# A change to a kernel

A Trainium2 kernel in Tile for eight cores. Each change is traced through the code before it is run; then its result is given, and at the end why.

## The inputs

From the reference program:

~~~python
D_MODEL = 1024
BATCH = 1
SEQ = 512
DEPTH = 1
MIX_WIDTH = D_MODEL
FOURIER_WIDTH = MIX_WIDTH // 2
N_FOURIER_GROUPS = 4
FOURIER_GROUP = FOURIER_WIDTH // N_FOURIER_GROUPS
N_DIFF_HEADS = 4
DIFF_V_DIM = (MIX_WIDTH - FOURIER_WIDTH) // N_DIFF_HEADS
DIFF_QK_DIM = DIFF_V_DIM // 2
Q_WIDTH = N_DIFF_HEADS * 2 * DIFF_QK_DIM
V_WIDTH = N_DIFF_HEADS * DIFF_V_DIM
IN_COLS = FOURIER_WIDTH + 2 * Q_WIDTH + V_WIDTH
Q_BLOCK = 128
N_BUCKETS = 32
MAX_DISTANCE = 128
N_EXPERTS = 32
TOP_K = 4
D_FF = D_MODEL
SWIGLU_ALPHA = 1.702
SWIGLU_LIMIT = 7.0
MOE_BLOCK = 128
EPS = 1e-6
kernel_name = "hybrid_fourier_diffattn_moe_block"
_drawn_inputs = setup_float32
def setup_float32(seed: int = 0) -> dict:
    key = jax.random.key(0)
    ks = jax.random.split(key, 24)
    f32 = jnp.float32
    L, D = DEPTH, D_MODEL
    nrm = lambda k, shape, s: jax.random.normal(k, shape, f32) * s
    return {
        "x": nrm(ks[0], (BATCH, SEQ, D), 1.0),
        "c": nrm(ks[1], (BATCH, D), 1.0),
        "w_ada": nrm(ks[2], (L, D, 6 * D), D ** -0.5),
        "b_ada": nrm(ks[3], (L, 6 * D), 0.1),
        "g_mix": 1.0 + nrm(ks[4], (L, D), 0.05),
        "w_in": nrm(ks[5], (L, D, IN_COLS), D ** -0.5),
        "w_fourier": nrm(ks[6], (L, N_FOURIER_GROUPS, FOURIER_GROUP, FOURIER_GROUP), FOURIER_GROUP ** -0.5),
        "q_norm_g": 1.0 + nrm(ks[7], (L, DIFF_QK_DIM), 0.05),
        "k_norm_g": 1.0 + nrm(ks[8], (L, DIFF_QK_DIM), 0.05),
        "lambda_q1": nrm(ks[9], (L, DIFF_QK_DIM), 0.1),
        "lambda_k1": nrm(ks[10], (L, DIFF_QK_DIM), 0.1),
        "lambda_q2": nrm(ks[11], (L, DIFF_QK_DIM), 0.1),
        "lambda_k2": nrm(ks[12], (L, DIFF_QK_DIM), 0.1),
        "g_subln": 1.0 + nrm(ks[13], (L, DIFF_V_DIM), 0.05),
        "w_out": nrm(ks[14], (L, MIX_WIDTH, D), MIX_WIDTH ** -0.5),
        "rel_bias": nrm(ks[15], (N_BUCKETS, N_DIFF_HEADS), 0.5),
        "g_ffn": 1.0 + nrm(ks[16], (L, D), 0.05),
        "w_router": nrm(ks[17], (L, D, N_EXPERTS), D ** -0.5),
        "b_router": nrm(ks[18], (L, N_EXPERTS), 0.01),
        "w1": nrm(ks[19], (L, N_EXPERTS, D, 2 * D_FF), D ** -0.5),
        "b1": nrm(ks[20], (L, N_EXPERTS, 2 * D_FF), 0.02),
        "w2": nrm(ks[21], (L, N_EXPERTS, D_FF, D), D_FF ** -0.5),
        "b2": nrm(ks[22], (L, N_EXPERTS, D), 0.02),
    }
def setup_float32(seed=0):
    import zlib
    import numpy as np
    out = dict(_drawn_inputs(seed))
    spreads = {}
    factors = {'q_norm_g': 4.398,
     'k_norm_g': 4.345,
     'lambda_q1': 24.9,
     'lambda_k1': 31.008,
     'lambda_k2': 33.04,
     'b_router': 3.31,
     'b1': 6.949,
     'b2': 8.0,
     'lambda_q2': 8.0}
    for name, (base, spread) in spreads.items():
        noise = np.random.default_rng([zlib.crc32(name.encode()), seed]).standard_normal(out[name].shape)
        drawn = base * np.exp(spread * noise) if base else spread * noise
        out[name] = __import__('jax').numpy.asarray(drawn.astype(out[name].dtype))
    for name, factor in factors.items():
        out[name] = (out[name] * factor).astype(out[name].dtype)
    return out
def setup_inputs():
    return {k: jnp.asarray(v).astype(jnp.bfloat16) for k, v in setup_float32(0).items()}
~~~

## The kernel

This version passes the check below. Parts that the changes do not touch are left out, as marked.

~~~python
import math
import ml_dtypes
import numpy as np
import concourse.bass as bass
from concourse import mybir
BF = mybir.dt.bfloat16
F32 = mybir.dt.float32
F32R = mybir.dt.float32r
I32 = mybir.dt.int32
ALU = mybir.AluOpType
ACTF = mybir.ActivationFunctionType
AX = mybir.AxisListType
# ... lines 13 to 15 left out
NBF = ml_dtypes.bfloat16
# ... lines 17 to 21 left out
def _bucket(rel):
    nb, max_exact = 16, 8
    n = np.abs(rel)
    nf = np.maximum(n, 1).astype(np.float32)
    lg = np.log(nf / np.float32(max_exact)).astype(np.float32)
    large = max_exact + (lg / np.float32(math.log(128 / max_exact)) * np.float32(nb - max_exact)).astype(np.int32)
    large = np.minimum(large, nb - 1)
    return np.where(rel > 0, nb, 0) + np.where(n < max_exact, n, large)
def _consts():
    i = np.arange(128)
    ident = np.eye(128)
    flip = ident[::-1]
    upper = (i[:, None] < i[None, :]).astype(np.float32)
    ones = np.ones((128, 128))
    iota = np.broadcast_to(i[None, :], (128, 128))
    th = 2 * np.pi * np.outer(i, i) / 128
    cc = np.cos(th) / math.sqrt(128)
    sc = -np.sin(th) / math.sqrt(128)
    fold = (i[:, None] % 64 == i[None, :] % 64)
    blk = (i[:, None] // 64 == i[None, :] // 64) / 64.0
    tab = np.stack([ident, flip, upper, ones, iota, cc, sc, fold, blk], 1).astype(NBF)
    t = np.arange(512)
    ts = 2 * np.pi * (np.outer(t, t) % 512) / 512
    dft = np.stack([np.cos(ts), np.sin(ts)], 1) / math.sqrt(512)
    rel = np.arange(1024) - 511
    b = _bucket(rel)
    oh = np.zeros((32, 1024), np.float32)
# ... lines 49 to 55 stand in the diff
    asg[:, 32:40] = np.arange(8) / 1024
    asg[:, 40:56] = e.reshape(8, 4)[:, 2:4].reshape(16)
    return tab, dft.astype(NBF), oh.astype(NBF), poh, sel, asg
def kernel(tc, ins, outs):
    nc = tc.nc
    V, A, P, T, SP = nc.vector, nc.scalar, nc.gpsimd, nc.tensor, nc.sync
    tab_np, dft_np, oh_np, poh_np, sel_np, asg_np = _consts()
    c_tab = nc.inline_tensor(tab_np, "c_tab")
    c_dft = nc.inline_tensor(dft_np, "c_dft")
# ... lines 65 to 70 left out
    x, c, w_ada = ins["x"], ins["c"], ins["w_ada"]
    pid = nc.partition_id()
    hd = pid // 2
    half = pid % 2
    ET = mybir.EngineType
    big = tc.alloc_tile_pool(name="big", bufs=1)
    cp = tc.alloc_tile_pool(name="cp", bufs=1)
    ps = tc.alloc_tile_pool(name="ps", bufs=8, space=bass.MemoryType.PSUM)
    def bank(shape, dt=F32, name="b"):
        return ps.tile(shape, dt, name=name, tag="b")
    IDB_t = cp.tile([128, 128], BF, name="idb")
    IDB = IDB_t[:]
    tab = cp.tile([128, 8, 128], BF, name="tab")
    FLIP, UPP, ONB, IOTA, CC, SC, FOLDB, BLKB = (tab[:, j, :] for j in range(8))
# ... lines 85 to 92 stand in the diff
    wrm = cp.tile([128, 128], BF, name="wrm")
    def warm(n):
        wp = bank([128, 128], name="wp")
        for i_ in range(4 * n):
            T.matmul(wp[:], wrm[:], wrm[:], start=True, stop=True)
    KB = 1024
    W1OFF = (0, 48 * KB, 96 * KB)
    W2OFF = (32 * KB, 80 * KB, 128 * KB)
    queue = []
    def at_off(shape, dt, name, kb):
        return big.tile(shape, dt, name=name, offset=kb * KB)
    def ld(out, in_):
        i = SP.dma_start(out=out, in_=in_)
        queue.append(i)
        if len(queue) > LIM:
            tc.add_manual_dep(i.ins, queue[-1 - LIM].ins.name, mybir.DependencyInfo(mybir.DependencyClass.Sync, mybir.DependencyReason.DATA), reason="bound the queue")
        return i
# ... lines 110 to 116 stand in the diff
    def load_w2(eidx, slot):
        w2t = big.tile([128, 8, 1024], BF, name="w2t", offset=W2OFF[slot])
        src2 = ins["w2"][0, bass.ds(eidx, 1)].rearrange("o (k p) f -> p (o k) f", p=128)
        for k in range(0, 8, 2):
# ... lines 121 to 129 stand in the diff
        A.preload_act_table_set("natural_log_exp_and_others")
        c_sb = fp.tile([128, 8], BF, name="c_sb")
        SP.dma_start(out=c_sb[:], in_=c.rearrange("o (p k) -> p (o k)", k=8))
        SP.dma_start(out=IDB, in_=c_tab[:, 0, :])
        wad1 = at_off([128, 8, 256], BF, "wad1", 136)
        wsrc = w_ada[0].rearrange("(p k) f -> p k f", k=8)
        for k in range(0, 8, 4):
            ld(wad1[:, k:k + 4, :], wsrc[:, k:k + 4, bass.ds(pid * 256, 256)])
        xs = at_off([128, 4, 1024], BF, "xs", 112)
        for t in range(4):
            base = (256 - half * 256 if t >= 2 else half * 256) + (t % 2) * 128
            ld(xs[:, t, :], x[0, bass.ds(base, 128), :])
        vrow = fp.tile([67, 128], BF, name="vrow")
        P.dma_start(out=vrow[0:48, :], in_=ins["b_ada"][0].rearrange("(k p) -> k p", p=128))
        P.dma_start(out=vrow[48:56, :], in_=ins["g_mix"][0].rearrange("(k p) -> k p", p=128))
        P.dma_start(out=vrow[56:64, :], in_=ins["g_ffn"][0].rearrange("(k p) -> k p", p=128))
        for j, nm in ((64, "q_norm_g"), (65, "k_norm_g")):
            P.dma_start(out=vrow[j:j + 1, :].rearrange("o (m e) -> o m e", m=2), in_=ins[nm][:, :].unsqueeze(1).broadcast_to([1, 2, 64]))
        P.dma_start(out=vrow[66:67, :], in_=ins["g_subln"][:, :])
        rb = fp.tile([32, 1], BF, name="rb")
        ohs = fp.tile([32, 1024], BF, name="ohs")
        wqb = at_off([128, 8, 4, 128], BF, "wqb", 120)
        wis = ins["w_in"][0].rearrange("(k p) (ty g e) -> p k ty g e", p=128, ty=4, g=4)
        for ty in (2, 1, 3, 0):
            if ty == 1:
                SP.dma_start(out=tab[:], in_=c_tab[:, 1:9, :])
                SP.dma_start(out=rb[:], in_=ins["rel_bias"][:, :])
                SP.dma_start(out=ohs[:], in_=c_oh[:])
            ld(wqb[:, :, ty, :], wis[:, :, ty, bass.ds(hd, 1), :].rearrange("p k o e -> p k (o e)"))
# ... lines 159 to 161 left out
        SP.dma_start(out=wf[:], in_=ins["w_fourier"][0, 0])
        lamv = fp.tile([128, 4, 64], BF, name="lamv")
        for j, nm in enumerate(("lambda_q1", "lambda_k1", "lambda_q2", "lambda_k2")):
            SP.dma_start(out=lamv[:, j, :], in_=ins[nm][:, :].broadcast_to([128, 64]))
        wad2 = fp.tile([128, 8, 512], BF, name="wad2")
        for k in range(0, 8, 2):
            ld(wad2[:, k:k + 2, :], wsrc[:, k:k + 2, bass.ds(2048 + pid * 512, 512)])
        bsl = fp.tile([4, 128], BF, name="bsl")
        SP.dma_start(out=bsl[:], in_=ins["b_ada"][0, bass.ds(2048 + pid * 512, 512)].rearrange("(k p) -> k p", p=128))
        dft = at_off([128, 4, 2, 256], BF, "dft", 140)
        for t in range(4):
            base = (256 - half * 256 if t >= 2 else half * 256) + (t % 2) * 128
            ld(dft[:, t], c_dft[bass.ds(base, 128), :, bass.ds(half * 256, 256)])
        wo = at_off([128, 8, 1024], BF, "wo", 48)
        wos = ins["w_out"][0].rearrange("(k p) d -> p k d", p=128)
        for k in range(8):
            ld(wo[:, k, :], wos[:, k, :])
        wrb = fp.tile([128, 8, 32], BF, name="wrb")
        SP.dma_start(out=wrb[:], in_=ins["w_router"][0].rearrange("(k p) e -> p k e", p=128))
        brb = fp.tile([1, 32], BF, name="brb")
        SP.dma_start(out=brb[:], in_=ins["b_router"][:, :])
        SP.dma_start(out=poh[:], in_=c_pid[bass.ds(pid, 1)].rearrange("o p k -> p (o k)"))
        xo = fp.tile([128, 512], BF, name="xo")
        for dh in range(2):
            for hf in range(2):
                SP.dma_start(out=xo[dh * 64 + hf * 32:dh * 64 + hf * 32 + 32, :], in_=x[0, bass.ds(pid * 32 + hf * 256, 32), dh * 512:(dh + 1) * 512])
        gfb = fp.tile([128, 512], BF, name="gfb")
        for dh in range(2):
# ... lines 190 to 197 stand in the diff
        V.memset(wrm[:], 0.0)
        warm(9)
        V.memset(epsc[:], EPS)
        e2t = fp.tile([2, 128], F32, name="e2t")
        V.memset(e2t[:], EPS)
        V.memset(e2t[0:1, :], 0.0)
        epsr = fp.tile([2, 128], F32R, name="epsr")
        V.tensor_copy(epsr[:], e2t[:])
        onf = fp.tile([1, 128], F32, name="onf")
# ... lines 207 to 212 left out
        A.activation(cf[:], c_sb[:], ACTF.Exp, scale=-1.0)
        V.tensor_scalar(cf[:], cf[:], 1.0, None, ALU.add)
        V.reciprocal(cf[:], cf[:])
        V.tensor_tensor(cf[:], cf[:], c_sb[:], ALU.mult)
        chl = fp.tile([128, 8, 2], BF, name="chl")
        V.tensor_copy(chl[:, :, 0], cf[:])
        V.tensor_tensor(chl[:, :, 1], cf[:], chl[:, :, 0], ALU.subtract)
        def mod_part(wt, nch, name):
            mp = bank([128, nch, 2], name=name)
            for j in range(nch):
                for k in range(8):
                    T.matmul(mp[:, j, :], wt[:, k, j * 128:(j + 1) * 128], chl[:, k, :], start=k == 0, stop=k == 7)
            mine = fp.tile([128, nch], F32, name=name + "m")
            V.tensor_reduce(mine[:], mp[:], AX.X, ALU.add)
# ... lines 227 to 229 left out
        with tc.collective(replica_groups=G8, shared_outs=[mall1[:]], sems=1) as cc:
            n = cc.remote_dma_broadcast_einops(mall1[:], m1[:], remote_sem=cc.sems[0], repeat="R p f -> S p R f")
            cc.wait_inc(cc.sems[0], n, acquire=[mall1[:]])
        ssq = fp.tile([128, 4], F32, name="ssq")
        junk = at_off([128, 2, 1024], BF, "junk", 128)
        V.scalar_tensor_tensor(junk[:, 1, :], xs[:, 0, :], 1.0, xs[:, 0, :], ALU.mult, ALU.mult, accum_out=ssq[:, 0:1])
        for t in range(1, 4):
            A.activation(junk[:, 0, :], xs[:, t, :], ACTF.Square, accum_out=ssq[:, t:t + 1])
        vps = bank([128, 67], BF, name="vps")
        T.transpose(vps[:], vrow[:], IDB[0:67, 0:67])
        xTp = [bank([128, 2, 512], BF, name="xp") for _ in range(4)]
        for t in range(4):
            for k in range(8):
                T.transpose(xTp[k // 2][:, k % 2, t * 128:(t + 1) * 128], xs[:, t, k * 128:(k + 1) * 128], IDB)
# ... lines 244 to 246 left out
        V.tensor_tensor(modT[:], mall1[:].rearrange("p r j -> p (r j)"), vecT[:, 0:16], ALU.add)
        acol = fp.tile([128, 8], F32, name="acol")
        V.scalar_tensor_tensor(acol[:], modT[:, 8:16], 1.0, vecT[:, 48:56], ALU.add, ALU.mult)
# ... lines 250 to 252 left out
        V.tensor_scalar(vecT[:, 64:65], vecT[:, 64:65], 0.125, None, ALU.mult)
        V.tensor_scalar(vecT[:, 66:67], vecT[:, 66:67], 0.8, None, ALU.mult)
        xa = at_off([128, 8, 512], F32R, "xa", 96)
        wq = at_off([128, 8, 4, 128], F32R, "wq", 80)
        warm(5)
        P.tensor_copy(wq[:, 0:4, 2, :], wqb[:, 0:4, 2, :])
        P.tensor_copy(wq[:, 4:8, 2, :], wqb[:, 4:8, 2, :])
        for k in range(8):
            if k in (1, 3, 5):
                A.activation(xa[:, k, :], xTp[k // 2][:, k % 2, :], ACTF.Copy, scale=acol[:, k:k + 1])
            else:
                V.tensor_scalar(xa[:, k, :], xTp[k // 2][:, k % 2, :], acol[:, k:k + 1], None, ALU.mult)
        A.copy(wq[:, :, 1, :], wqb[:, :, 1, :])
        P.tensor_copy(wq[:, :, 3, :], wqb[:, :, 3, :])
        P.tensor_copy(wq[:, :, 0, :], wqb[:, :, 0, :])
# ... lines 268 to 270 left out
        A.activation(lnv[:], ssq[:], ACTF.Ln, scale=1.0 / 1024, bias=epsc[:])
        A.activation(rinv[:], lnv[:], ACTF.Exp, scale=-0.5)
        A.activation(rv[:, :, 0], lnv[:], ACTF.Exp, scale=0.5)
        V.tensor_scalar(rv[:, :, 1], ssq[:], 1.0 / 1024, EPS, ALU.mult, ALU.add)
# ... lines 275 to 278 left out
        V.tensor_copy(idr[:], IDB)
# ... lines 280 to 304 left out
        P.dma_start(out=line_d[:].rearrange("(o n) -> o n", o=1), in_=lsb[:])
# ... lines 306 to 405 left out
        def four1():
            for tt in range(2):
# ... lines 408 to 411 left out
                for j in range(2):
# ... lines 413 to 415 left out
                    else:
                        A.activation(v12[:, t, :], fpz[:, j, :], ACTF.Copy, scale=rinv[:, t:t + 1])
        def four2():
            yfp = bank([128, 256], name="yfp")
# ... lines 420 to 422 left out
            A.copy(mixT[:, 0, :], yfp[:])
# ... lines 424 to 436 left out
        mrp = bank([4, 128], name="mrp")
        T.transpose(mrp[:], m2_[:], IDF)
        mrow = fp.tile([4, 128], F32, name="mrow")
        V.tensor_tensor(mrow[:], mrp[:], bsl[:], ALU.add)
        with tc.collective(replica_groups=G8, shared_outs=[mod_d[:]], sems=1) as cc:
            n = cc.remote_dma_broadcast_einops(mod_d[:], mrow[:], remote_sem=cc.sems[0], repeat="R p f -> S (R p) f")
            cc.wait_inc(cc.sems[0], n, acquire=[mod_d[:]])
        modB = at_off([128, 3, 512], F32, "modB", 122)
        msrc = mod_d[:].rearrange("(v h q) p -> h v (q p)", v=4, h=2)
        for dh in range(2):
            P.dma_start(out=modB[dh * 64:(dh + 1) * 64], in_=msrc[dh:dh + 1, 0:3, :].broadcast_to([64, 3, 512]))
        wrr = fp.tile([128, 8, 32], F32R, name="wrr")
        P.tensor_copy(wrr[:], wrb[:])
        brr = fp.tile([1, 32], F32R, name="brr")
        P.tensor_copy(brr[:], brb[:])
        a2b = at_off([128, 512], F32, "a2b", 132)
        P.tensor_scalar(modB[:, 2, :], modB[:, 2, :], 1.0, None, ALU.add)
        P.tensor_tensor(a2b[:], modB[:, 2, :], gfb[:], ALU.mult)
# ... lines 455 to 457 left out
        V.tensor_scalar(lamc[:], rs[:].rearrange("p (i m) -> p i m", m=2)[:, :, 1], lam[:], None, ALU.mult)
        V.tensor_scalar(rs[:], rs[:], linv[:], None, ALU.mult)
# ... lines 460 to 463 left out
        for i in range(2):
            V.tensor_scalar(ot[:, i, :], op[:, 2 * i + 1, :], lamc[:, i:i + 1], None, ALU.mult)
            V.scalar_tensor_tensor(osb[:, i, :], op[:, 2 * i, :], rs[:, 2 * i:2 * i + 1], ot[:, i, :], ALU.mult, ALU.subtract)
            A.activation(ot[:, i, :], osb[:, i, :], ACTF.Square, accum_out=oss[:, i:i + 1])
        A.activation(oss[:], oss[:], ACTF.Ln, scale=1.0 / 128, bias=epsl[:])
        A.activation(oss[:], oss[:], ACTF.Exp, scale=-0.5)
        otp = bank([128, 2, 128], BF, name="otp")
        for i in range(2):
            V.tensor_scalar(onb[:, i, :], osb[:, i, :], oss[:, i:i + 1], None, ALU.mult)
            T.transpose(otp[:, i, :], onb[:, i, :], IDB)
        V.tensor_scalar(mixT[:, 1, :], otp[:].rearrange("p a b -> p (a b)"), vecT[:, 66:67], None, ALU.mult)
        mx = fp.tile([128, 2, 8, 32], BF, name="mx")
        with tc.collective(replica_groups=G8, shared_outs=[mx[:]], sems=1) as cc:
            n = cc.remote_dma_broadcast_einops(mx[:], mixT[:], remote_sem=cc.sems[0], rearrange="R p c (S t) -> S p c R t")
            cc.wait_inc(cc.sems[0], n, acquire=[mx[:]])
        xm = bank([128, 512], name="xm")
        for ck in range(8):
            cs, h = ck // 4, ck % 4
            for dh in range(2):
                T.matmul(xm[dh * 64:(dh + 1) * 64, :], mx[:, cs, 2 * h:2 * h + 2, :].rearrange("p a b -> p (a b)"), wo[:, cs * 4 + h, dh * 512:(dh + 1) * 512], start=ck == 0, stop=ck == 7)
        warm(8)
        V.tensor_tensor(x2[:], xm[:], modB[:, 0, :], ALU.mult)
        V.tensor_tensor(x2[:], x2[:], xo[:], ALU.add)
        sqj = fp.tile([128, 512], BF, name="sqj")
        sq1 = fp.tile([128, 1], F32, name="sq1")
        A.activation(sqj[:], x2[:], ACTF.Square, accum_out=sq1[:])
        fo = bank([128, 1], name="fo")
        T.matmul(fo[:], FOLD, sq1[:], start=True, stop=True)
        warm(10)
        ri2 = fp.tile([128, 1], F32, name="ri2")
        A.activation(ri2[:], fo[:], ACTF.Ln, scale=1.0 / 1024, bias=epsc[:])
        A.activation(ri2[:], ri2[:], ACTF.Exp, scale=-0.5)
        h2f = at_off([128, 512], F32, "h2f", 130)
# ... lines 497 to 502 stand in the diff
        h2T = at_off([128, 4, 128], F32R, "h2T", 134)
        A.copy(h2T[:], hT[:])
        lgp = bank([64, 32], name="lgp")
        for k in range(8):
            T.matmul(lgp[:], h2T[:, k % 4, (k // 4) * 64:(k // 4) * 64 + 64], wrr[:, k, :], start=k == 0, stop=False)
        T.matmul(lgp[:], onr[0:1, 0:64], brr[:], start=False, stop=True)
        warm(16)
        lg = fp.tile([64, 32], F32, name="lg")
# ... lines 511 to 514 left out
        V.tensor_scalar(ntop[:], top[:, 0:1], -1.0, None, ALU.mult)
        ex = fp.tile([64, 32], F32, name="ex")
        A.activation(ex[:], lg[:], ACTF.Exp, bias=ntop[:])
        A.preload_act_table_set("sigmoid_and_others")
        exm = fp.tile([64, 32], F32, name="exm")
        gs = fp.tile([64, 1], F32, name="gs")
        V.scalar_tensor_tensor(exm[:], lg[:], top[:, 3:4], ex[:], ALU.is_ge, ALU.mult, accum_out=gs[:])
        V.reciprocal(gs[:], gs[:])
        V.tensor_scalar(gate[:], exm[:], gs[:], None, ALU.mult)
    mp = tc.alloc_tile_pool(name="mp", bufs=1, reuse_waits="tile")
    h2a = mp.tile([128, 4, 1024], BF, name="h2a")
    gal = mp.tile([128, 4, 32], F32, name="gal")
    with tc.collective(replica_groups=G8, shared_outs=[h2a[:], gal[:]], sems=2) as cc:
        n2 = 0
        for dh in range(2):
            n2 += cc.remote_dma_broadcast_einops(h2a[:, :, dh * 512:(dh + 1) * 512], h2b[dh * 64:(dh + 1) * 64, :], remote_sem=cc.sems[1], repeat="R (p j) f -> S (R p) j f", sizes={"j": 4})
        n1 = cc.remote_dma_broadcast_einops(gal[:], gate[:], remote_sem=cc.sems[0], repeat="R (p j) f -> S (R p) j f", sizes={"j": 4})
        cc.wait_inc(cc.sems[1], n2, acquire=[h2a[:]])
        cc.wait_inc(cc.sems[0], n1, acquire=[gal[:]])
    mk = mp.tile([128, 4, 32], BF, name="mk")
    mki = V.tensor_scalar(mk[:], gal[:], 0.0, None, ALU.is_gt)
    first = len(queue)
    w1s[1] = load_w1(pid * 4 + 1, 1)
    w2s[1] = load_w2(pid * 4 + 1, 1)
    tc.add_manual_dep(queue[first].ins, mki.ins.name, mybir.DependencyInfo(mybir.DependencyClass.Sync, mybir.DependencyReason.DATA), reason="leave the queues to the exchange")
    rk = bank([128, 4, 32], name="rk")
    T.matmul(rk[:], UPP, mk[:], start=True, stop=False)
    for d in range(1, 4):
        T.matmul(rk[:, d:4, :], ONB, mk[:, 0:4 - d, :], start=False, stop=d == 3)
# ... lines 544 to 583 stand in the diff
        t8 = mp.tile([128, 8], F32, name="ast8")
        t16 = mp.tile([128, 2, 16], F32, name="ast16")
        ro = mp.tile([128, 1], F32, name="asro")
# ... lines 587 to 778 stand in the diff
    t1 = big.tile([128, 512], F32, name="t1", offset=66 * KB)
    gtf = big.tile([128, 512], F32, name="gtf", offset=76 * KB)
    for dh in range(2):
        SP.dma_start(out=gtf[dh * 64:(dh + 1) * 64, :], in_=msrc[dh:dh + 1, 3, :].broadcast_to([64, 512]))
    fall = big.tile([128, 8, 512], BF, name="fall", offset=68 * KB)
    for dh in range(2):
# ... lines 785 to 791 stand in the diff
            else:
                V.tensor_tensor(outp[:, j, ds_], cpp[:], accb[:, j, ds_], ALU.add)
    with tc.collective(replica_groups=G8, shared_outs=[part[:]], sems=2) as cc:
        ns_ = []
        for dh in range(2):
            hs, ds_ = slice(dh * 64, dh * 64 + 64), slice(dh * 512, dh * 512 + 512)
            ns_.append(cc.remote_dma_broadcast_einops(part[hs], outp[:, :, ds_], remote_sem=cc.sems[dh], rearrange="R (S p) j f -> S (p j) R f"))
        for dh in range(2):
            cc.wait_inc(cc.sems[dh], ns_[dh], acquire=[part[dh * 64:(dh + 1) * 64]])
    ysp = [bank([128, 512], name="ysp") for _ in range(2)]
    for dh in range(2):
        hs = slice(dh * 64, dh * 64 + 64)
        for r in range(8):
            T.matmul(ysp[dh][hs, :], IDB[hs, hs], part[hs, r, :], start=r == 0, stop=r == 7)
        V.tensor_tensor(t1[hs, :], ysp[dh][hs, :], gtf[hs, :], ALU.mult)
        V.tensor_tensor(fin[hs, :], t1[hs, :], x2[hs, :], ALU.add)
    with tc.collective(replica_groups=G8, shared_outs=[fall[:]], sems=2) as cc:
        ns_ = []
        for dh in range(2):
            hs = slice(dh * 64, dh * 64 + 64)
            ns_.append(cc.remote_dma_broadcast_einops(fall[hs], fin[hs, :], remote_sem=cc.sems[dh], repeat="R p f -> S p R f"))
        for dh in range(2):
            cc.wait_inc(cc.sems[dh], ns_[dh], acquire=[fall[dh * 64:(dh + 1) * 64]])
    for dh in range(2):
        for hf in range(2):
            SP.dma_start(out=outs[0][0, hf * 256:(hf + 1) * 256, dh * 512:(dh + 1) * 512].rearrange("(r i) d -> i r d", r=8), in_=fall[dh * 64 + hf * 32:dh * 64 + hf * 32 + 32, :, :])
# ... lines 818 to 820 left out
    cp.release()
    big.release()
~~~

## The check

Each version is built for the chip and then run in the instruction-level simulator with its race detector on. The run must end, and the outputs must be finite and agree with the reference within bounds. A version can fail by a data race, a semaphore race, a deadlock, NaN or inf, wrong values, a read of memory that it has not written, or a refusal by the build. The simulator fills memory that was never written with NaN and refuses most reads of bytes that still belong to an earlier tile. Tile gives a tile its slot at its first write; tiles of one tag take their slots in the order in which the code first writes them, while other ready work may be reordered; a deadlock over slots is found when the kernel is built.

## Change 1, to the kernel above

~~~diff
--- before.py
+++ after.py
@@ -49,7 +49,7 @@
     oh[b, np.arange(1024)] = 1
     oh[:, 1023] = 0
     poh = np.broadcast_to(np.eye(8, dtype=np.float32)[:, None, :], (8, 128, 8)).copy()
-    sel = np.broadcast_to(np.eye(6)[:, :, None], (6, 6, 64)).astype(NBF)
+    sel = np.broadcast_to(np.eye(4)[:, :, None], (4, 4, 128)).astype(NBF)
     e = np.arange(32)
     asg = np.zeros((128, 56), np.float32)
     asg[:, 0:32] = e / 64
@@ -85,8 +85,9 @@
     x2 = cp.tile([128, 512], F32, name="x2")
     epsc = cp.tile([128, 1], F32, name="epsc")
     poh = cp.tile([128, 8], F32, name="poh")
-    bias = cp.tile([6, 4, 512], BF, name="bias")
-    sel = cp.tile([6, 6, 64], BF, name="sel")
+    b2t = cp.tile([4, 1024], BF, name="b2t")
+    b1T = cp.tile([128, 2, 256], F32, name="b1T")
+    sel = cp.tile([4, 4, 128], BF, name="sel")
     asg = cp.tile([128, 56], F32, name="asg")
     h2b = cp.tile([128, 512], BF, name="h2b")
     gate = cp.tile([64, 32], F32, name="gate")
@@ -110,7 +111,7 @@
     def load_w1(eidx, slot):
         w1t = big.tile([128, 8, 2048], BF, name="w1t", offset=W1OFF[slot])
         src1 = ins["w1"][0, bass.ds(eidx, 1)].rearrange("o (k p) f -> p (o k) f", p=128)
-        for n in (0, 2, 1, 3):
+        for n in range(4):
             for k in range(0, 8, 2):
                 ld(w1t[:, k:k + 2, n * 512:(n + 1) * 512], src1[:, k:k + 2, n * 512:(n + 1) * 512])
         return w1t
@@ -121,9 +122,6 @@
             for n in range(2):
                 ld(w2t[:, k:k + 2, n * 512:(n + 1) * 512], src2[:, k:k + 2, n * 512:(n + 1) * 512])
         return w2t
-    def load_bias(e, eidx, q):
-        q.dma_start(out=bias[0:4, e, :], in_=ins["b1"][0, bass.ds(eidx, 1), :].rearrange("o (n f) -> (o n) f", n=4))
-        q.dma_start(out=bias[4:6, e, :], in_=ins["b2"][0, bass.ds(eidx, 1), :].rearrange("o (n f) -> (o n) f", n=2))
     order = tc.manual_schedule()
     order.__enter__()
     with tc.tile_pool(name="fp", bufs=1) as fp:
@@ -190,8 +188,9 @@
             SP.dma_start(out=gfb[dh * 64:(dh + 1) * 64, :], in_=ins["g_ffn"][:, dh * 512:(dh + 1) * 512].broadcast_to([64, 512]))
         SP.dma_start(out=sel[:], in_=c_sel[:])
         SP.dma_start(out=asg[:], in_=c_asg[:])
-        for e in range(2):
-            load_bias(e, pid * 4 + e, SP)
+        SP.dma_start(out=b2t[0:2, :], in_=ins["b2"][0, bass.ds(pid * 4, 2), :])
+        b1r = at_off([128, 2, 256], BF, "b1r", 128)
+        SP.dma_start(out=b1r[:], in_=ins["b1"][0].rearrange("(r e) (c f) -> (e c) r f", r=2, c=8))
         w1s, w2s = {}, {}
         w1s[0] = load_w1(pid * 4, 0)
         w2s[0] = load_w2(pid * 4, 0)
@@ -497,6 +496,12 @@
         V.scalar_tensor_tensor(h2f[:], x2[:], ri2[:], a2b[:], ALU.mult, ALU.mult)
         V.tensor_tensor(h2b[:], h2f[:], modB[:, 1, :], ALU.add)
         V.tensor_tensor(h2f[:], h2f[:], modB[:, 1, :], ALU.add)
+        btp = bank([128, 2, 256], BF, name="btp")
+        for par in range(2):
+            for r in range(2):
+                T.transpose(btp[:, par, r * 128:(r + 1) * 128], b1r[:, r, :].rearrange("p (f two) -> p f two", two=2)[:, :, par], IDB)
+        A.copy(b1T[:, 0], btp[:, 0])
+        A.activation(b1T[:, 1], btp[:, 1], ACTF.Copy, bias=1.0)
         hT = bank([128, 4, 128], name="hT")
         for q_ in range(4):
             T.transpose(hT[:, q_, :], h2f[:, q_ * 128:(q_ + 1) * 128], IDF)
@@ -544,40 +549,124 @@
     cn = bank([128, 32], name="cn")
     for j in range(4):
         T.matmul(cn[:], ONB, mk[:, j, :], start=j == 0, stop=j == 3)
+    CE = [ET.PE, ET.Activation, ET.DVE, ET.Pool]
     rke = mp.tile([128, 4, 32], F32, name="rke")
+    rown = mp.tile([128, 4, 4], F32, name="rown")
+    ghl = mp.tile([128, 4, 4, 2], BF, name="ghl")
+    sts, ys, Ss, hgs, gcs = {}, {}, {}, {}, {}
+    def slots(e):
+        return 128 if e < 3 else 64
+    def sel_build(rc, S, dbl=False):
+        if dbl:
+            V.tensor_tensor(S[:].rearrange("p j (a b) -> p (j a) b", a=2).rearrange("p (j a) b -> p j a b", a=2), IOTA[:, 0:64].unsqueeze(1).unsqueeze(1).broadcast_to([128, 4, 2, 64]), rc.unsqueeze(3).broadcast_to([128, 4, 2, 64]), ALU.is_equal)
+        else:
+            V.tensor_tensor(S[:], IOTA.unsqueeze(1).broadcast_to([128, 4, 128]), rc.broadcast_to([128, 4, 128]), ALU.is_equal)
+    def newS():
+        return mp.tile([128, 4, 128], BF, name="S", tag="S", bufs=2)
+    def newhg():
+        return mp.tile([128, 8, 128], BF, name="hg", tag="hg", bufs=2)
+    def begin(e):
+        Ss[e] = newS()
+        sel_build(rown[:, :, e:e + 1], Ss[e], e == 3) if e < 3 else sel_build(rown[:, :, e:e + 1].broadcast_to([128, 4, 2]), Ss[e], True)
+        hgs[e] = newhg()
+        sts[e] = mp.tile([128, 4, 128], BF, name="st%d" % e)
+        ys[e] = mp.tile([128, 1024 if e < 3 else 512], BF, name="y%d" % e)
+        gcs[e] = mp.tile([128, 1], F32, name="gc%d" % e)
+    def gather(S, hg, ns):
+        for n in range(2):
+            gp_ = bank([128, 4, ns], name="gp_")
+            for k in range(4):
+                kk = n * 4 + k
+                for j in range(4):
+                    T.matmul(gp_[:, k, :], h2a[:, j, kk * 128:(kk + 1) * 128], S[:, j, 0:ns], start=j == 0, stop=j == 3)
+            (A.copy if n else V.tensor_copy)(hg[:, n * 4:(n + 1) * 4, 0:ns], gp_[:])
+    def scatter(e, S, st, gc):
+        stp = bank([128, 4, 128], BF, name="stp")
+        for j in range(4):
+            T.transpose(stp[:, j, :], S[:, j, :], IDB)
+        A.copy(st[:], stp[:])
+        gq = bank([128, 2], name="gq")
+        for j in range(4):
+            T.matmul(gq[:], S[:, j, :], ghl[:, j, e, :], start=j == 0, stop=j == 3)
+        V.tensor_reduce(gc[:], gq[:], AX.X, ALU.add)
+    def g1(e, hg, act, s, ns):
+        w1t = w1s[e]
+        nch = 256 // ns
+        zp = bank([128, nch, 2, ns], name="zp")
+        for c_ in range(nch):
+            cc_ = s * nch + c_
+            for par in range(2):
+                for k in range(8):
+                    wv = w1t[:, k, cc_ * 256:(cc_ + 1) * 256].rearrange("p (f two) -> p f two", two=2)
+                    T.matmul(zp[:, c_, par, :], wv[:, :, par], hg[:, k, 0:ns], start=k == 0, stop=k == 7)
+        g = mp.tile([128, nch, ns], F32, name="g", tag="g", bufs=2)
+        l = mp.tile([128, nch, ns], BF, name="l", tag="l", bufs=1)
+        sg = mp.tile([128, nch, ns], BF, name="sg", tag="sg", bufs=2)
+        for c_ in range(nch):
+            cc_ = s * nch + c_
+            V.tensor_scalar(g[:, c_, :], zp[:, c_, 0, :], b1o[:, e, 0, cc_:cc_ + 1], 7.0, ALU.add, ALU.min)
+        A.activation(sg[:], g[:], ACTF.Sigmoid, scale=1.702)
+        for c_ in range(nch):
+            cc_ = s * nch + c_
+            V.tensor_scalar(l[:, c_, :], zp[:, c_, 1, :], b1o[:, e, 1, cc_:cc_ + 1], 8.0, ALU.add, ALU.min)
+        V.scalar_tensor_tensor(l[:], l[:], -6.0, g[:], ALU.max, ALU.mult)
+        V.tensor_tensor(act[:, s * nch:(s + 1) * nch, 0:ns], l[:], sg[:], ALU.mult)
+    def g2(e, act, y, gc):
+        w2t = w2s[e]
+        yp = [bank([128, 512], name="yp") for dh in range(2)]
+        for c_ in range(8):
+            for dh in range(2):
+                T.matmul(yp[dh][:], act[:, c_, :], w2t[:, c_, dh * 512:(dh + 1) * 512], start=c_ == 0, stop=False)
+        for dh in range(2):
+            T.matmul(yp[dh][:], sel[:, e, :], b2t[:, dh * 512:(dh + 1) * 512], start=False, stop=True)
+        V.tensor_scalar(y[:, 0:512], yp[0][:], gc[:], None, ALU.mult)
+        A.activation(y[:, 512:1024], yp[1][:], ACTF.Copy, scale=gc[:])
+    def newact():
+        return mp.tile([128, 8, 128], BF, name="act", tag="act", bufs=2)
+    def acc_blocks(blocks, js=range(4)):
+        for j in js:
+            cps = [bank([128, 512], name="cp%d" % dh) for dh in range(2)]
+            for i_, (st, y) in enumerate(blocks):
+                for dh in range(2):
+                    T.matmul(cps[dh][:], st[:, j, :], y[:, dh * 512:(dh + 1) * 512], start=i_ == 0, stop=i_ == len(blocks) - 1 and dh == 0)
+            lo, hi = accb[:, j, 0:512], accb[:, j, 512:1024]
+            T.matmul(cps[1][:], IDB, hi, start=False, stop=True)
+            V.tensor_tensor(lo, cps[0][:], lo, ALU.add)
+            A.copy(hi, cps[1][:])
     V.scalar_tensor_tensor(rke[:], mk[:], 8192.0, rk[:], ALU.mult, ALU.add)
-    V.tensor_scalar(rke[:], rke[:], -8192.0, None, ALU.add)
+    V.tensor_scalar(rown[:, :, 0:2], rke[:, :, bass.ds(pid * 4, 2)], -8192.0, None, ALU.add)
+    begin(0)
+    gather(Ss[0], hgs[0], 128)
     cns = mp.tile([128, 32], F32, name="cns")
     V.tensor_copy(cns[:], cn[:])
     cni = mp.tile([128, 32], I32, name="cni")
     V.tensor_copy(cni[:], cn[:])
-    rown = mp.tile([128, 4, 4], F32, name="rown")
-    gown = mp.tile([128, 4, 4], F32, name="gown")
-    CE = [ET.PE, ET.Activation, ET.DVE, ET.Pool]
+    b1o = mp.tile([128, 4, 2, 8], F32, name="b1o")
     own = mp.tile([128, 4], I32, name="own")
-    V.tensor_copy(rown[:, :, 0:2], rke[:, :, bass.ds(pid * 4, 2)])
-    V.tensor_copy(gown[:, :, 0:2], gal[:, :, bass.ds(pid * 4, 2)])
+    for e in range(2):
+        V.tensor_copy(b1o[:, e], b1T[:, :, bass.ds(pid * 32 + e * 8, 8)])
+    V.tensor_copy(ghl[:, :, 0:2, 0], gal[:, :, bass.ds(pid * 4, 2)])
+    V.tensor_tensor(ghl[:, :, 0:2, 1], gal[:, :, bass.ds(pid * 4, 2)], ghl[:, :, 0:2, 0], ALU.subtract)
     V.tensor_copy(own[:, 0:2], cni[:, bass.ds(pid * 4, 2)])
     nreg = {}
-    for e in range(2):
-        nreg[e] = nc.values_load(own[0:1, e:e + 1], engines=CE, min_val=0, max_val=512)
     cown = mp.tile([128, 2], F32, name="cown")
     V.tensor_copy(cown[:], cns[:, bass.ds(pid * 4, 2)])
     er, late, anyreg = {}, {}, []
     def assign():
         w = mp.tile([128, 8, 4], F32, name="asw")
-        V.scalar_tensor_tensor(w[:].rearrange("p c e -> p (c e)"), cns[:], 64.0, asg[:, 0:32], ALU.max, ALU.add)
+        P.tensor_scalar(w[:].rearrange("p c e -> p (c e)"), cns[:], 64.0, None, ALU.max)
+        P.tensor_tensor(w[:].rearrange("p c e -> p (c e)"), w[:].rearrange("p c e -> p (c e)"), asg[:, 0:32], ALU.add)
         wd = mp.tile([128, 8, 2], F32, name="aswd")
-        V.tensor_copy(wd[:], w[:, :, 2:4])
+        P.tensor_copy(wd[:], w[:, :, 2:4])
         wdf = wd[:].rearrange("p c h -> p (c h)")
         cnd = mp.tile([128, 8, 2], F32, name="ascn")
-        V.tensor_copy(cnd[:], cns[:].rearrange("p (c e) -> p c e", e=4)[:, :, 2:4])
+        P.tensor_copy(cnd[:], cns[:].rearrange("p (c e) -> p c e", e=4)[:, :, 2:4])
         cmp_ = mp.tile([128, 16, 16], BF, name="ascmp")
         rD = mp.tile([128, 16], F32, name="asrd")
-        V.tensor_tensor(cmp_[:], wdf.unsqueeze(1).broadcast_to([128, 16, 16]), wdf.unsqueeze(2).broadcast_to([128, 16, 16]), ALU.is_gt)
-        V.tensor_reduce(rD[:], cmp_[:], AX.X, ALU.add)
+        ENG.tensor_tensor(cmp_[:], wdf.unsqueeze(1).broadcast_to([128, 16, 16]), wdf.unsqueeze(2).broadcast_to([128, 16, 16]), ALU.is_gt)
+        ENG.tensor_reduce(rD[:], cmp_[:], AX.X, ALU.add)
         ld = mp.tile([128, 8], F32, name="asld")
-        V.tensor_tensor(ld[:], w[:, :, 0], w[:, :, 1], ALU.add)
+        ENG.tensor_tensor(ld[:], w[:, :, 0], w[:, :, 1], ALU.add)
         m = mp.tile([128, 8, 16], F32, name="asm")
         mo = mp.tile([128, 16], F32, name="asmo")
         rC = mp.tile([128, 8], F32, name="asrc")
@@ -587,192 +676,114 @@
         res = mp.tile([128, 2, 2], F32, name="asres")
         resi = mp.tile([128, 2, 2], I32, name="asresi")
         for r in range(2):
-            V.tensor_tensor(ld[:], ld[:], asg[:, 32:40], ALU.add)
+            ENG.tensor_tensor(ld[:], ld[:], asg[:, 32:40], ALU.add)
             c2 = cmp_[:, 0:4, :].rearrange("p a b -> p (a b)").rearrange("p (a b) -> p a b", b=8)
-            V.tensor_tensor(c2, ld[:].unsqueeze(1).broadcast_to([128, 8, 8]), ld[:].unsqueeze(2).broadcast_to([128, 8, 8]), ALU.is_lt)
-            V.tensor_reduce(rC[:], c2, AX.X, ALU.add)
+            ENG.tensor_tensor(c2, ld[:].unsqueeze(1).broadcast_to([128, 8, 8]), ld[:].unsqueeze(2).broadcast_to([128, 8, 8]), ALU.is_lt)
+            ENG.tensor_reduce(rC[:], c2, AX.X, ALU.add)
             if r:
-                V.tensor_scalar(rC[:], rC[:], 8.0, None, ALU.add)
-            V.tensor_tensor(t8[:], rC[:], poh[:], ALU.mult)
-            V.tensor_reduce(ro[:], t8[:], AX.X, ALU.add)
-            V.tensor_scalar(mo[:], rD[:], ro[:], None, ALU.is_equal)
-            V.tensor_tensor(t16[:, 0], mo[:], asg[:, 40:56], ALU.mult)
-            V.tensor_tensor(t16[:, 1], mo[:], cnd[:].rearrange("p c h -> p (c h)"), ALU.mult)
-            V.tensor_reduce(res[:, r], t16[:], AX.X, ALU.add)
+                ENG.tensor_scalar(rC[:], rC[:], 8.0, None, ALU.add)
+            ENG.tensor_tensor(t8[:], rC[:], poh[:], ALU.mult)
+            ENG.tensor_reduce(ro[:], t8[:], AX.X, ALU.add)
+            ENG.tensor_scalar(mo[:], rD[:], ro[:], None, ALU.is_equal)
+            ENG.tensor_tensor(t16[:, 0], mo[:], asg[:, 40:56], ALU.mult)
+            ENG.tensor_tensor(t16[:, 1], mo[:], cnd[:].rearrange("p c h -> p (c h)"), ALU.mult)
+            ENG.tensor_reduce(res[:, r], t16[:], AX.X, ALU.add)
             if r == 0:
-                V.tensor_tensor(m[:], rD[:].unsqueeze(1).broadcast_to([128, 8, 16]), rC[:].unsqueeze(2).broadcast_to([128, 8, 16]), ALU.is_equal)
-                V.tensor_tensor(m[:], m[:], wdf.unsqueeze(1).broadcast_to([128, 8, 16]), ALU.mult)
-                V.tensor_reduce(t8[:], m[:], AX.X, ALU.add)
-                V.tensor_tensor(ld[:], ld[:], t8[:], ALU.add)
-        V.tensor_copy(resi[:], res[:])
-        V.tensor_scalar(t8[:, 0:1], res[:, 1, 1:2], 64.0, None, ALU.add)
-        V.tensor_tensor(t8[:, 0:1], t8[:, 0:1], res[:, 0, 1:2], ALU.max)
-        V.tensor_tensor(t8[:, 0:1], t8[:, 0:1], cown[:, 1:2], ALU.max)
-        anyi = mp.tile([128, 1], I32, name="anyi")
-        V.tensor_copy(anyi[:], t8[:, 0:1])
+                ENG.tensor_tensor(m[:], rD[:].unsqueeze(1).broadcast_to([128, 8, 16]), rC[:].unsqueeze(2).broadcast_to([128, 8, 16]), ALU.is_equal)
+                ENG.tensor_tensor(m[:], m[:], wdf.unsqueeze(1).broadcast_to([128, 8, 16]), ALU.mult)
+                ENG.tensor_reduce(t8[:], m[:], AX.X, ALU.add)
+                ENG.tensor_tensor(ld[:], ld[:], t8[:], ALU.add)
+            yield
+        ENG.tensor_copy(resi[:], res[:])
+        ENG.tensor_scalar(t8[:, 0:1], res[:, 1, 1:2], 64.0, None, ALU.add)
+        ENG.tensor_tensor(t8[:, 1:2], t8[:, 0:1], res[:, 0, 1:2], ALU.max)
+        ENG.tensor_tensor(t8[:, 0:1], t8[:, 1:2], cown[:, 1:2], ALU.max)
+        anyi = mp.tile([128, 2], I32, name="anyi")
+        ENG.tensor_copy(anyi[:], t8[:, 0:2])
         late["anyi"], late["resi"] = anyi, resi
         for r in range(2):
             er[2 + r] = nc.values_load(resi[0:1, r, 0:1], engines=[ET.SP, ET.DVE], min_val=0, max_val=31)
-            V.tensor_copy(rown[:, :, 2 + r:3 + r], rke[:, :, bass.ds(er[2 + r], 1)])
-            V.tensor_copy(gown[:, :, 2 + r:3 + r], gal[:, :, bass.ds(er[2 + r], 1)])
         for r in (2, 3):
-            load_bias(r, er[r], SP)
+            SP.dma_start(out=b2t[r:r + 1, :], in_=ins["b2"][0, bass.ds(er[r], 1), :])
         w1s[2] = load_w1(er[2], 2)
         w2s[2] = load_w2(er[2], 2)
+        yield
+        V.tensor_scalar(rke[:], rke[:], -8192.0, None, ALU.add)
+        for r in (2, 3):
+            V.tensor_copy(rown[:, :, r:r + 1], rke[:, :, bass.ds(er[r], 1)])
+            V.tensor_copy(b1o[:, r], b1T[:, :, bass.ds(er[r] * 8, 8)])
+            V.tensor_copy(ghl[:, :, r:r + 1, 0], gal[:, :, bass.ds(er[r], 1)])
+            V.tensor_tensor(ghl[:, :, r:r + 1, 1], gal[:, :, bass.ds(er[r], 1)], ghl[:, :, r:r + 1, 0], ALU.subtract)
     def load_rest():
         w1s[3] = load_w1(er[3], 0)
         w2s[3] = load_w2(er[3], 0)
+    ENG = V
     accb = mp.tile([128, 4, 1024], BF, name="accb")
-    P.memset(accb[:], 0.0)
-    sts, ys, Ss, hgs = {}, {}, {}, {}
-    def sel_build(e, ns, base, S):
-        rc = rown[:, :, e:e + 1]
-        if base:
-            rb_ = mp.tile([128, 4, 1], F32, name="rb_", tag="rb_", bufs=2)
-            V.tensor_scalar(rb_[:], rc, -float(base), None, ALU.add)
-            rc = rb_[:]
-        V.tensor_tensor(S[:], IOTA[:, 0:ns].unsqueeze(1).broadcast_to([128, 4, ns]), rc.broadcast_to([128, 4, ns]), ALU.is_equal)
-    def gate_build(e, S64, Sd):
-        P.tensor_tensor(Sd[:], S64.unsqueeze(2).broadcast_to([128, 4, 2, 64]), gown[:, :, e:e + 1].unsqueeze(3).broadcast_to([128, 4, 2, 64]), ALU.mult)
-    def scatter(Sd, st):
-        stp = bank([128, 4, 128], BF, name="stp")
-        for j in range(4):
-            T.transpose(stp[:, j, :], Sd[:, j].rearrange("p a b -> p (a b)"), IDB)
-        A.copy(st[:], stp[:])
-    def gather(S, hg, ns):
-        for n in range(2):
-            gp_ = bank([128, 4, ns], name="gp_")
-            for k in range(4):
-                kk = n * 4 + k
-                for j in range(4):
-                    T.matmul(gp_[:, k, :], h2a[:, j, kk * 128:(kk + 1) * 128], S[:, j, :], start=j == 0, stop=j == 3)
-            (A.copy if n else V.tensor_copy)(hg[:, n * 4:(n + 1) * 4, :], gp_[:])
-    def g1(e, hg64, act, n):
-        w1t = w1s[e]
-        zp = bank([128, 512], name="zp")
-        for k in range(8):
-            for h in range(2):
-                T.matmul(zp[h * 64:(h + 1) * 64, :], hg64[:, k, :], w1t[:, k, (2 * h + n) * 512:(2 * h + n + 1) * 512], start=k == 0, stop=False)
-        for h in range(2):
-            T.matmul(zp[h * 64:(h + 1) * 64, :], sel[:, 2 * h + n, :], bias[:, e, :], start=False, stop=True)
-        zv = zp[:].rearrange("p (f two) -> p f two", two=2)
-        g = mp.tile([128, 256], F32, name="g", tag="g", bufs=2)
-        V.tensor_scalar(g[:], zv[:, :, 0], 7.0, None, ALU.min)
-        sg = mp.tile([128, 256], BF, name="sg", tag="sg", bufs=2)
-        A.activation(sg[:], g[:], ACTF.Sigmoid, scale=1.702)
-        l = mp.tile([128, 256], BF, name="l", tag="l", bufs=1)
-        V.tensor_scalar(l[:], zv[:, :, 1], 7.0, -7.0, ALU.min, ALU.max)
-        V.scalar_tensor_tensor(l[:], l[:], 1.0, g[:], ALU.add, ALU.mult)
-        V.tensor_tensor(act[:, n * 256:(n + 1) * 256], l[:], sg[:], ALU.mult)
-    def tr(act, at):
-        atp = bank([128, 4, 128], BF, name="atp")
-        for c_ in range(4):
-            T.transpose(atp[:, c_, :], act[:, c_ * 128:(c_ + 1) * 128], IDB)
-        A.copy(at[:], atp[:])
-    def g2(e, at, y):
-        w2t = w2s[e]
-        yp = bank([128, 512], name="yp")
-        for i_ in range(8):
-            c_, h = i_ // 2, i_ % 2
-            for dh in range(2):
-                T.matmul(yp[dh * 64:(dh + 1) * 64, :], at[:, c_, h * 64:(h + 1) * 64], w2t[:, h * 4 + c_, dh * 512:(dh + 1) * 512], start=i_ == 0, stop=False)
-        for dh in range(2):
-            T.matmul(yp[dh * 64:(dh + 1) * 64, :], sel[:, 4 + dh, :], bias[:, e, :], start=False, stop=True)
-        A.copy(y[:], yp[:])
-    def newact():
-        return mp.tile([128, 512], BF, name="act", tag="act", bufs=2)
-    def newat():
-        return mp.tile([128, 4, 128], BF, name="at", tag="at", bufs=2)
-    def newSd():
-        return mp.tile([128, 4, 2, 64], BF, name="Sd", tag="Sd", bufs=2)
-    def acc_blocks(blocks, js=range(4)):
-        for j in js:
-            cps = [bank([128, 512], name="cp%d" % dh) for dh in range(2)]
-            for i_, (st, y) in enumerate(blocks):
-                for dh in range(2):
-                    T.matmul(cps[dh][:], st[dh * 64:(dh + 1) * 64, j, :], y[dh * 64:(dh + 1) * 64, :], start=i_ == 0, stop=i_ == len(blocks) - 1 and dh == 0)
-            lo, hi = accb[:, j, 0:512], accb[:, j, 512:1024]
-            T.matmul(cps[1][:], IDB, hi, start=False, stop=True)
-            V.tensor_tensor(lo, cps[0][:], lo, ALU.add)
-            A.copy(hi, cps[1][:])
-    stx = [mp.tile([128, 4, 128], BF, name="stx%d" % b) for b in range(2)]
-    yx = [mp.tile([128, 512], BF, name="yx%d" % b) for b in range(2)]
-    def pair(e, hg, acts, ats, yy, mid, mid2):
-        g1(e, hg[:, :, 0:64], acts[0], 0)
-        g1(e, hg[:, :, 0:64], acts[0], 1)
-        g1(e, hg[:, :, 64:128], acts[1], 0)
-        tr(acts[0], ats[0])
-        g1(e, hg[:, :, 64:128], acts[1], 1)
-        g2(e, ats[0], yy[0])
-        mid()
-        tr(acts[1], ats[1])
-        mid2()
-        g2(e, ats[1], yy[1])
+    stx = mp.tile([128, 4, 128], BF, name="stx")
+    yx = mp.tile([128, 1024], BF, name="yx")
+    gcx = mp.tile([128, 1], F32, name="gcx")
     def extra(e, base, tiles=None):
         with tc.If(nreg[e] > base):
             if tiles is None:
-                Sx = mp.tile([128, 4, 128], BF, name="Sx", tag="S", bufs=2)
-                hgx = mp.tile([128, 8, 128], BF, name="hgx", tag="hg", bufs=2)
-                tiles = [newact(), newact()], [newat(), newat()], [newSd(), newSd()], Sx, hgx
-            acts, ats, Sds, Sx, hgx = tiles
-            sel_build(e, 128, base, Sx)
+                tiles = newS(), newhg(), newact(), mp.tile([128, 4, 1], F32, name="rb_", tag="rb_", bufs=1)
+            Sx, hgx, act, rb_ = tiles
+            V.tensor_scalar(rb_[:], rown[:, :, e:e + 1], -float(base), None, ALU.add)
+            sel_build(rb_[:], Sx)
             gather(Sx, hgx, 128)
-            for b in range(2):
-                gate_build(e, Sx[:, :, b * 64:(b + 1) * 64], Sds[b])
-            def mid2():
-                for b in range(2):
-                    scatter(Sds[b], stx[b])
-            pair(e, hgx, acts, ats, yx, lambda: None, mid2)
-            acc_blocks([(stx[b], yx[b]) for b in range(2)])
+            for s in range(4):
+                g1(e, hgx, act, s, 128)
+            scatter(e, Sx, stx, gcx)
+            g2(e, act, yx, gcx)
+            acc_blocks([(stx, yx)])
             if base + 128 < 512:
                 extra(e, base + 128, tiles)
-    def begin(e):
-        nb = 2 if e < 3 else 1
-        Ss[e] = mp.tile([128, 4, 64 * nb], BF, name="S", tag="S", bufs=2)
-        sel_build(e, 64 * nb, 0, Ss[e])
-        hgs[e] = mp.tile([128, 8, 64 * nb], BF, name="hg", tag="hg", bufs=2)
-        for b in range(nb):
-            sds[e, b] = newSd()
-            gate_build(e, Ss[e][:, :, b * 64:(b + 1) * 64], sds[e, b])
-            sts[e, b] = mp.tile([128, 4, 128], BF, name="st%d%d" % (e, b), tag="st%d%d" % (e, b))
-            ys[e, b] = mp.tile([128, 512], BF, name="y%d%d" % (e, b), tag="y%d%d" % (e, b))
-    def front(e):
-        gather(Ss[e], hgs[e], 64 * (2 if e < 3 else 1))
-    def front2(e):
-        for b in range(2 if e < 3 else 1):
-            scatter(sds[e, b], sts[e, b])
-    sds = {}
-    begin(0)
-    front(0)
-    front2(0)
-    for e in range(4):
-        if e < 3:
-            begin(e + 1)
-            def mid():
-                front(e + 1)
-                if e == 0:
-                    assign()
-            pair(e, hgs[e], [newact(), newact()], [newat(), newat()], [ys[e, 0], ys[e, 1]], mid, lambda: front2(e + 1))
-        else:
-            blocks = [(sts[i_, b], ys[i_, b]) for i_ in range(3) for b in range(2)]
-            a0, at0 = newact(), newat()
-            g1(e, hgs[e], a0, 0)
-            g1(e, hgs[e], a0, 1)
-            acc_blocks(blocks, range(3))
-            tr(a0, at0)
-            acc_blocks(blocks, range(3, 4))
-            g2(e, at0, ys[e, 0])
+    asn = assign()
+    for e in range(2):
+        nreg[e] = nc.values_load(own[0:1, e:e + 1], engines=CE, min_val=0, max_val=512)
+    for e in range(3):
+        act = newact()
+        g1(e, hgs[e], act, 0, 128)
         if e == 0:
+            next(asn)
+        g1(e, hgs[e], act, 1, 128)
+        if e == 0:
+            next(asn)
+        g1(e, hgs[e], act, 2, 128)
+        if e == 0:
+            next(asn)
+        begin(e + 1)
+        g1(e, hgs[e], act, 3, 128)
+        gather(Ss[e + 1], hgs[e + 1], slots(e + 1))
+        scatter(e, Ss[e], sts[e], gcs[e])
+        g2(e, act, ys[e], gcs[e])
+        if e == 0:
+            next(asn, None)
+            P.memset(accb[:], 0.0)
             extra(0, 128)
             load_rest()
         if e == 2:
             anyreg.append(nc.values_load(late["anyi"][0:1, 0:1], engines=CE, min_val=0, max_val=1024))
+            anyreg.append(nc.values_load(late["anyi"][0:1, 1:2], engines=CE, min_val=0, max_val=1024))
+    blocks = [(sts[i_], ys[i_]) for i_ in range(3)]
+    act = newact()
+    g1(3, hgs[3], act, 0, 64)
+    scatter(3, Ss[3], sts[3], gcs[3])
+    g1(3, hgs[3], act, 1, 64)
+    acc_blocks(blocks)
+    yp = bank([128, 512], name="yp")
+    for c_ in range(8):
+        for dh in range(2):
+            T.matmul(yp[dh * 64:(dh + 1) * 64, :], act[:, c_, 0:64], w2s[3][:, c_, dh * 512:(dh + 1) * 512], start=c_ == 0, stop=False)
+    for dh in range(2):
+        T.matmul(yp[dh * 64:(dh + 1) * 64, :], sel[:, 3, 0:64], b2t[:, dh * 512:(dh + 1) * 512], start=False, stop=True)
+    A.activation(ys[3][:], yp[:], ACTF.Copy, scale=gcs[3][:])
     with tc.If(anyreg[0] > 128):
-        for r in range(2):
-            nreg[2 + r] = nc.values_load(late["resi"][0:1, r, 1:2], engines=CE, min_val=0, max_val=512)
         extra(1, 128)
-        extra(2, 128)
-        extra(3, 64)
+        with tc.If(anyreg[1] > 128):
+            for r in range(2):
+                nreg[2 + r] = nc.values_load(late["resi"][0:1, r, 1:2], engines=CE, min_val=0, max_val=512)
+            extra(2, 128)
+            extra(3, 64)
     outp = big.tile([128, 4, 1024], BF, name="outp", offset=48 * KB)
     part = big.tile([128, 8, 512], BF, name="part", offset=56 * KB)
     fin = big.tile([128, 512], BF, name="fin", offset=64 * KB)
@@ -785,7 +796,7 @@
         hs, ds_ = slice(dh * 64, dh * 64 + 64), slice(dh * 512, dh * 512 + 512)
         for j in range(4):
             cpp = bank([128, 512], name="cpp")
-            T.matmul(cpp[:], sts[3, 0][hs, j, :], ys[3, 0][hs, :], start=True, stop=j % 2 == 0)
+            T.matmul(cpp[:], sts[3][hs, j, :], ys[3][hs, :], start=True, stop=j % 2 == 0)
             if j % 2:
                 T.matmul(cpp[:], IDB, accb[:, j, ds_], start=False, stop=True)
                 A.copy(outp[:, j, ds_], cpp[:])
~~~

### Trace

1. The hunks, in order:
 - `sel` becomes a [4,4,128] selector instead of [6,6,64].
 - `cp` loses `bias` and gains `b2t` [4,1024] BF and `b1T` [128,2,256] F32. `sel` changes shape with its constant.
 - `load_w1` issues column blocks 0,1,2,3 instead of 0,2,1,3.
 - `load_bias` is removed.
 - The early section DMAs `b2t[0:2]`, and places `b1r` [128,2,256] BF in `big` at 128 KB.
 - After `h2b`/`h2f`, a bank `btp` takes four transposes of `b1r`, and `A.copy` and `A.activation` fill `b1T`.
 - - The expert section is rewritten: 128-slot blocks, tags S, hg, act, g, l, sg, a generator `assign`, `b1o`, `ghl`, `st`/`y`/`gc` per expert, and gating on y.
 - `anyi` has two columns, with a nested `If` for experts 2 and 3.
 - The tail uses `sts[3]` and `ys[3]`.

2. `sel`: `np.eye(4)[:, :, None]` broadcast to (4,4,128). `sel[:, e, :]` is [4,128] with ones in row e, so `b2t` contributes row e to every slot. For e=0 the contraction also reads `b2t` rows 2 and 3, where a NaN times zero would be NaN. Are they written by then? `assign` yields after r=0, after r=1, and after the loads. The calls are `next(asn)` after s=0, 1 and 2 of e=0. The third call runs `SP.dma_start(out=b2t[r:r + 1, :]...)` for r=2,3, and `g2(0)` comes later in code, so the tracked dependency makes it wait. Closed.

3. `load_w1` order: the destination and source slices use the same n, so each block still lands in place. `ld` inside `assign` is rebound to a tile, but `load_w1` uses the outer function's `ld`. Closed.

4. The `b1` view: "(r e) (c f) -> (e c) r f" with r=2, e=16, c=8, f=256 gives 128 partitions and element (e·8+c, r, f). After transpose, column r·128+e·8+c is expert (16r+e) times 8 plus c. Reads at `pid * 32 + e * 8` and `er[r] * 8` match this index. For expert 31 the slice is 248..255, inside 256. `btp` is BF, 1 KB per partition, one bank. The `bias=1.0` on the odd half gives l+1, and the limits 8.0 and -6.0 are the old 7 and -7 shifted by one. The values agree.

5. Where `b1r` lives: `b1r = at_off([128, 2, 256], BF, "b1r", 128)` has 2·256·2 = 1024 bytes per partition, so bytes 128 KB to 129 KB of `big`. Of the tiles whose offsets are printed, which others use them, in code order?
 - `junk = at_off([128, 2, 1024], BF, "junk", 128)` has 4096 bytes: 128 KB to 132 KB.
 - `h2f` is 130 to 132, `a2b` 132 to 134, `modB` 122 to 128, `h2T` 134 to 136, `wad1` 136 to 140, `dft` 140 to 144. None of these touches 128 to 129.
 - `w2s[2]` is 128 to 144, written much later.
 So `junk` covers `b1r` wholly.

6. Which is written first? The first write of `b1r` is `SP.dma_start(out=b1r[:], ...)`, before `w1s[0] = load_w1(pid * 4, 0)`. The first write of `junk` is `V.scalar_tensor_tensor(junk[:, 1, :], xs[:, 0, :], ...)`, after the first collective, further down. So in code order `b1r` takes the bytes and `junk` is the later owner. The readers of `b1r` are the transposes `T.transpose(btp[:, par, ...], b1r[:, r, :]...)`, placed after `V.tensor_tensor(h2b[:], ...)`. Hence the bytes are released to `junk` only after those transposes.

7. Could those transposes run before `junk` is written, so the wait is satisfiable? They write `btp`, of bank tag "b" with 8 buffers, and tiles of one tag are first written in code order. `fo` is a tile of that tag written earlier: `T.matmul(fo[:], FOLD, sq1[:], ...)`. `sq1` comes from `x2`, `x2` from `xm`, and `xm` from `mx`, broadcast from `mixT`. `mixT[:, 0, :]` is copied from `yfp`, whose inputs sit in left-out lines, but `v12` visibly uses `scale=rinv[:, t:t + 1]`. `rinv` is `Exp` of `lnv`, and `lnv` is `Ln` of `ssq`. `ssq` is the accumulator output of the very instructions that write `junk`: `accum_out=ssq[:, 0:1]` for t=0 and the `Square` loop for t=1 to 3.

8. The same follows with queue order alone. The code stands under `tc.manual_schedule()`; PE's matmuls and transposes run in program order by the Trainium skill's TensorE page, and the `b1r` transposes are behind `fo` and `xm` on that queue.

9. The cycle: the first write to `junk` waits for `b1r` to be released; `b1r` is released after the `btp` transposes; those follow `fo`; `fo` needs `sq1`, which traces back through the mixer to `ssq`; `ssq` is produced by the instruction that writes `junk`. Could `junk[:, 1, :]` at 130 to 132 escape, being disjoint from 128 to 129? The tile takes its place as a whole at its first write. Even if tracked by bytes, `A.activation(junk[:, 0, :], xs[:, t, :], ACTF.Square, ...)` writes 128 to 130 and yields `ssq[:, 1:4]`, which `lnv` reads whole. No escape on printed lines.

10. Remaining places, briefly. `rown[:, :, 0:2]` subtracts 8192 before `begin(0)`, while `rke` is shifted only in the last `assign` segment, where slices 2 and 3 are copied afterwards, so no double shift. `P.memset(accb[:], 0.0)` precedes `extra(0, 128)`, the first accumulation. `zp` is [128,2,2,128] F32 = 2 KB, one bank, groups one after another. Pool operations in `assign` touch SBUF only. For e=3, `dbl` repeats 64 slots twice, so partitions 64 to 127 of `st3` and `gc3` match the two row halves of `yp`. `outp` to `fall` keep their old places. No second fault is evident.

11. Forecast: the new early DMA takes bytes that the squares' scratch tile `junk` must own before the new tile's only reader can be reached. This holds on every schedule, because the transposes depend through bank order on results of the squares. The build's slot search should report the cycle. If placement did not wait, the failure would instead be overwritten `b1r` bytes read by the transposes, a lesser possibility.

Verdict before the run: it deadlocks (chance of passing: 5 in 100).

### Result

The version deadlocked.

~~~text
concourse.bass_interp.DeadlockException: Deadlock detected!
Tile junk_313 (needed by I-315, InstActivation from kernel.py::236) is waiting for a slot of tag 'offset=131072 bytes=4096 bufs=1 align_bytes=32' of pool 'big' (bufs=1); live tiles on the bytes of that tag's free slots: b1r_201.
If tiles on the same bytes must be live at the same time, give one of them other bytes, for example with offset= or a larger ring window.
Core 0, ins I-316, InstActivation from kernel.py::236 deadlocked waiting for instruction I-315, InstActivation from kernel.py::236 to complete in instruction I-316
Core 0, ins I-317, InstActivation from kernel.py::236 deadlocked waiting for instruction I-316, InstActivation from kernel.py::236 to complete in instruction I-317
Core 0, ins I-357, InstTensorCopy from kernel.py::244 deadlocked waiting for instruction I-314, InstTensorScalarPtr from kernel.py::234 to start in instruction I-357
Core 0, ins I-359, InstTensorTensor from kernel.py::246 deadlocked waiting for instruction I-357, InstTensorCopy from kernel.py::244 to complete in instruction I-359
Core 0, ins I-361, InstTensorScalarPtr from kernel.py::248 deadlocked waiting for instruction I-359, InstTensorTensor from kernel.py::246 to complete in instruction I-361
Core 0, ins I-361, InstTensorScalarPtr from kernel.py::248 deadlocked waiting for instruction I-357, InstTensorCopy from kernel.py::244 to complete in instruction I-361
Core 0, ins I-362, InstTensorCopy from kernel.py::249 deadlocked waiting for instruction I-359, InstTensorTensor from kernel.py::246 to complete in instruction I-362
Core 0, ins I-362, InstTensorCopy from kernel.py::249 deadlocked waiting for instruction I-361, InstTensorScalarPtr from kernel.py::248 to start in instruction I-362
Core 0, ins I-364, InstTensorCopy from kernel.py::251 deadlocked waiting for instruction I-362, InstTensorCopy from kernel.py::249 to complete in instruction I-364
Core 0, ins I-365, InstTensorScalarPtr from kernel.py:
~~~

## Trying a fix

Step 9 found it: `junk_313`, needed by I-315, a `Square` at line 236, wants 4096 bytes at 131072 (128 KB), held by `b1r_201`. The cut message agrees. `b1r` must be read out before `junk` is written; advancing its transposes needs no new SBUF bytes.

~~~diff
--- before.py
+++ after.py
@@ -230,4 +230,10 @@
             n = cc.remote_dma_broadcast_einops(mall1[:], m1[:], remote_sem=cc.sems[0], repeat="R p f -> S p R f")
             cc.wait_inc(cc.sems[0], n, acquire=[mall1[:]])
+        btp = bank([128, 2, 256], BF, name="btp")
+        for par in range(2):
+            for r in range(2):
+                T.transpose(btp[:, par, r * 128:(r + 1) * 128], b1r[:, r, :].rearrange("p (f two) -> p f two", two=2)[:, :, par], IDB)
+        A.copy(b1T[:, 0], btp[:, 0])
+        A.activation(b1T[:, 1], btp[:, 1], ACTF.Copy, bias=1.0)
         ssq = fp.tile([128, 4], F32, name="ssq")
         junk = at_off([128, 2, 1024], BF, "junk", 128)
@@ -497,10 +503,4 @@
         V.tensor_tensor(h2b[:], h2f[:], modB[:, 1, :], ALU.add)
         V.tensor_tensor(h2f[:], h2f[:], modB[:, 1, :], ALU.add)
-        btp = bank([128, 2, 256], BF, name="btp")
-        for par in range(2):
-            for r in range(2):
-                T.transpose(btp[:, par, r * 128:(r + 1) * 128], b1r[:, r, :].rearrange("p (f two) -> p f two", two=2)[:, :, par], IDB)
-        A.copy(b1T[:, 0], btp[:, 0])
-        A.activation(b1T[:, 1], btp[:, 1], ACTF.Copy, bias=1.0)
         hT = bank([128, 4, 128], name="hT")
         for q_ in range(4):
~~~

The transposes now need only `IDB` and the `b1r` load, both issued earlier, so `b1r` is released without any result of the squares and `junk` can take its bytes. `btp` takes one bank briefly before `vps` and the four `xTp` tiles, within the eight. `b1T` lives in `cp` until the experts. The remaining risk is a fault in the rewritten expert section, or its space total, which the deadlock hid. Chance of passing: 84 in 100.

The patched version passed the check.

The run confirms that reading `b1r` before `junk` is written removes the cycle, and that the expert section has no fault the check finds; nothing was run on a chip. The patch cures the fault. "need only `IDB` and the `b1r` load" is false: they also need a bank and follow `mod_part` on the tensor queue. Given up: the overlap of the squares and `x` transposes with the early loads queued before `b1r`.

## Why change 1 failed

Tiles placed by offset on overlapping bytes keep their first writes in program order, and each waits for the last use of the earlier ones; the message asks for other bytes only "If tiles on the same bytes must be live at the same time". Here they need not be. Before the change, `load_bias` put `b1` into `bias` in pool `cp`, so no early load held the bytes of `junk`.

On a chip. The build stops while the instructions are being ordered, so no program exists and nothing reaches a chip.

The trace in hindsight. The forecast was right, and by the true cause. Step 5 (the overlap), step 6 (which is written first) and step 9 (the cycle) decided it, and they hold. Step 7 rested partly on left-out lines, since the inputs of `yfp` are not printed. A second link needs none of them: the printed `V.tensor_scalar(vecT[:, 66:67], ...)` stands behind the `junk[:, 1, :]` instruction on the same engine, and `mixT[:, 1, :]` reads its result, so under the manual schedule the cycle closes in printed code. Step 9's doubt about `junk[:, 1, :]` is settled: the message gives the slot the tile's full size, so it is placed whole. Step 11's alternative, overwritten bytes, did not occur. Step 10 found no second fault, and the patched version, with `b1r` still at 128 KB and only its readers moved, passes.

To carry over. When a change gives a new tile a fixed offset and loads it early but reads it late, list every tile on those bytes between its first write and its last read, and check whether that read depends on a write to any of them, for instance through data, through the order of an engine's queue, or through the order in which tiles of one tag are first written.
